# A change to a kernel

A Trainium2 kernel in raw Bass. Each change is traced through the code before it is run; then its result is given, and at the end why.

## The inputs

From the reference program:

~~~python
D_MODEL = 2048
BATCH = 1
SEQ = 256
DEPTH = 1
DEC_BATCH = 8
DEC_SEQ = 8
PAST_LEN = 2048
PAGE_SIZE = 128
MIX_WIDTH = D_MODEL
POOL_WIDTH = MIX_WIDTH // 2
POOL_WINDOWS = (2, 4, 8, 16)
POOL_GROUPS = len(POOL_WINDOWS)
POOL_GROUP_DIM = POOL_WIDTH // POOL_GROUPS
POOL_CACHE = max(POOL_WINDOWS) - 1
HG_WIDTH = MIX_WIDTH - POOL_WIDTH
HG_HEAD_DIM = 128
HG_HEADS = HG_WIDTH // HG_HEAD_DIM
CHUNK = 16
D_FF = ((8 * D_MODEL // 3 + 255) // 256) * 256
IN_COLS = POOL_WIDTH + 4 * HG_WIDTH
EPS = 1e-6
kernel_name = "hybrid_pool_hgrn2_decode_step"
_drawn_inputs = setup_inputs
def setup_inputs(seed: int = 0) -> dict:
    key = jax.random.key(seed)
    ks = jax.random.split(key, 20)
    nrm = lambda k, s, sc: jax.random.normal(k, s, jnp.float32) * sc
    return {
        "x_prompt": nrm(ks[0], (BATCH, SEQ, D_MODEL), 1.0),
        "x_sample": nrm(ks[1], (DEC_BATCH, DEC_SEQ, D_MODEL), 1.0),
        "cache_pool": nrm(ks[2], (DEPTH, DEC_BATCH, POOL_CACHE, POOL_WIDTH), 1.0),
        "state_hgrn": nrm(ks[3], (DEPTH, DEC_BATCH, HG_HEADS, HG_HEAD_DIM, HG_HEAD_DIM), 0.3),
        "lb_param": nrm(ks[4], (DEPTH + 1, HG_WIDTH), 0.1),
        "norm1": 1.0 + nrm(ks[5], (DEPTH, D_MODEL), 0.02),
        "w_in": nrm(ks[6], (DEPTH, D_MODEL, IN_COLS), D_MODEL ** -0.5),
        "w_pool": nrm(ks[7], (DEPTH, POOL_GROUPS, POOL_GROUP_DIM, POOL_GROUP_DIM), POOL_GROUP_DIM ** -0.5),
        "pool_scale": 1.0 + nrm(ks[8], (DEPTH, POOL_WIDTH), 0.02),
        "hg_norm": 1.0 + nrm(ks[9], (DEPTH, HG_WIDTH), 0.02),
        "w_o": nrm(ks[10], (DEPTH, MIX_WIDTH, D_MODEL), MIX_WIDTH ** -0.5),
        "norm2": 1.0 + nrm(ks[11], (DEPTH, D_MODEL), 0.02),
        "w_gate": nrm(ks[12], (DEPTH, D_MODEL, D_FF), D_MODEL ** -0.5),
        "w_up": nrm(ks[13], (DEPTH, D_MODEL, D_FF), D_MODEL ** -0.5),
        "w_down": nrm(ks[14], (DEPTH, D_FF, D_MODEL), D_FF ** -0.5),
        "norm_f": 1.0 + nrm(ks[15], (D_MODEL,), 0.02),
    }
def setup_inputs(seed=0):
    import zlib
    import numpy as np
    out = dict(_drawn_inputs(seed))
    spreads = {}
    factors = {'pool_scale': 5.481, 'hg_norm': 7.692, 'norm2': 4.665, 'norm_f': 2.739}
    for name, (base, spread) in spreads.items():
        noise = np.random.default_rng([zlib.crc32(name.encode()), seed]).standard_normal(out[name].shape)
        drawn = base * np.exp(spread * noise) if base else spread * noise
        out[name] = __import__('jax').numpy.asarray(drawn.astype(out[name].dtype))
    for name, factor in factors.items():
        out[name] = (out[name] * factor).astype(out[name].dtype)
    return out
~~~

## The kernel

This version passes the check below. Parts that the changes do not touch are left out, as marked.

~~~python
from contextlib import ExitStack
import concourse.bass as bass
from concourse import mybir
F32 = mybir.dt.float32
F32R = mybir.dt.float32r
BF16 = mybir.dt.bfloat16
U32 = mybir.dt.uint32
ALU = mybir.AluOpType
ACT = mybir.ActivationFunctionType
MUL, ADD, SUB = ALU.mult, ALU.add, ALU.subtract
P = 128
D = 2048
# ... lines 13 to 15 left out
TP, NB, TS = 256, 8, 8
NS = NB * TS
HB, HS = NB // 2, NS // 2
N = TP + NS
CH = 128
NC = TP // CH
# ... lines 22 to 26 left out
HEADS = 8
# ... lines 28 to 32 left out
LP, LS = 7, 3
# ... lines 34 to 38 left out
C_MS = C_MP + LP * P
C_BM = C_MS + LS * (NS // 2)
# ... lines 41 to 48 left out
QSTEP = 32
# ... lines 50 to 52 left out
def constant_table(np):
# ... lines 54 to 57 left out
    for level in range(LP):
        half, size = 2 ** level, 2 ** (level + 1)
        t = np.array([t for t in range(CH) if t % size >= half])[None, :]
        m = ((s // size == t // size) & (s % size < half)).astype(np.float32)
        for ch in range(NC):
            c[:, C_MP + level * P + ch * 64:C_MP + level * P + ch * 64 + 64] = m[::-1] if ch else m
        if level < LS:
            c[:NS, C_MS + level * 32:C_MS + level * 32 + 32] = m[:NS, :32]
    for b in range(HB):
        for copy in range(3):
            c[copy * HS + b * TS:copy * HS + (b + 1) * TS, C_BM + b] = 1
    for g, w in enumerate(WINDOWS):
        c[:, C_IC + 16 * g:C_IC + 16 * g + 16] = 1 / np.minimum(np.arange(16) + 1, w).astype(np.float32)
    return c
def hybrid_kernel(nc, x_prompt, x_sample, cache_pool, state_hgrn, lb_param, norm1, w_in, w_pool, pool_scale,
# ... lines 73 to 81 left out
    with ctx:
# ... lines 83 to 100 left out
        v_rep = keep("v_rep", [P, 6 * HS])
# ... lines 102 to 127 left out
        zq, ga = region(early, [(n, [P, N], F32) for n in ("zq", "ga")])
        tl = region(early, [(f"t{l}", [P, (N if l <= LS else TP) // 2 ** (l + 1), 4], F32) for l in range(LP + 1)])
        qr = region(early, [(f"qr{l}", [P, N if l <= LS else TP], F32) for l in range(LP + 1)])
        kx0, kp = region(early, [("kx0", [P, N], F32), ("kp", [P, TP], F32)])
        km = region(early, [(f"km{l}", [P, CH], F32) for l in range(LP)])
        ks = [kx0[:, TP:N]] + [t[:, :] for t in region(early, [(f"ks{l}", [P, NS], F32) for l in range(1, LS + 1)])]
# ... lines 134 to 143 left out
        sc, scs = region(late, [("sc", [P, NC, CH], F32), ("scs", [P, P], F32)])
        s0, sn = region(late, [("s0", [P, NB, P], F32), ("sn", [P, NB, P], F32)])
        k3, v3 = region(late, [("k3", [P, 2, P], F32R), ("v3", [3 * HS, 2, P], F32R)])
# ... lines 147 to 151 left out
        bank = [ctx.enter_context(nc.psum_tensor(f"bank{i}", [P, 512], F32)) for i in range(8)]
        zb, (SA, SB, SC, TV, TK, OT) = bank[:2], bank[2:]
        ident = cst[:, C_ID:C_ID + P]
        def pcol(name, i):
            at = 0
            for n, r in PARAMS:
                if n == name:
                    return par[:, bass.ds(i + at, 1)]
                at += r
# ... lines 161 to 169 left out
        fill_done, par_t, par_ready, lb_max, lb_exp, lb_ready = (
            sem(n) for n in ("fill_done", "par_t", "par_ready", "lb_max", "lb_exp", "lb_ready"))
# ... lines 172 to 185 left out
            sem(n) for n in ("v_tr", "k_tr", "vt_ready", "kt_ready", "vm_ready", "sc_mm", "sc_put", "put_go"))
        v_thrice, k_thrice, v3_lo, k3_lo = (sem(n) for n in ("v_thrice", "k_thrice", "v3_lo", "k3_lo"))
        st_mm, s1_ready, s2_ready, s2_stored, sdec_ready, sn_mm, sn_ready, sn_stored = (
            sem(n) for n in ("st_mm", "s1_ready", "s2_ready", "s2_stored", "sdec_ready", "sn_mm", "sn_ready", "sn_stored"))
        o_mm, o_squared, o_std, o_rec, o_scaled, o_back, o_kept = (
            sem(n) for n in ("o_mm", "o_squared", "o_std", "o_rec", "o_scaled", "o_back", "o_kept"))
        g_act, gated, gm_hi, gm_lo, oss_fill, qm_zero = (
            sem(n) for n in ("g_act", "gated", "gm_hi", "gm_lo", "oss_fill", "qm_zero"))
        x1_sq, x1_acc, h2_hi, h2_lo = (sem(n) for n in ("x1_sq", "x1_acc", "h2_hi", "h2_lo"))
        gate_act, hid_ready, hid_hi, hid_lo = (
            sem(n) for n in ("gate_act", "hid_ready", "hid_hi", "hid_lo"))
        x2_scaled, x2_sq, x2_acc, last_sq, y_tr, y_copied, y_rec, y_scaled_a, y_scaled_v = (
            sem(n) for n in ("x2_scaled", "x2_sq", "x2_acc", "last_sq", "y_tr", "y_copied", "y_rec", "y_scaled_a",
                             "y_scaled_v"))
        block = ctx.enter_context(nc.Block())
        def after(eng, semaphore, value):
            if not isinstance(value, int) or value > 0:
                eng.wait_ge(semaphore, value)
        AHEAD = 3
        def thrice(rep, src):
            return (rep[:, 0:6 * HS].rearrange("p (i c t) -> p i c t", i=2, c=3),
                    src.rearrange("p (i t) -> p i t", i=2).unsqueeze(2).to_broadcast([P, 2, 3, HS]))
        HALF = ((0, 8), (8, 16))
        def first_raw(quarter):
            both = raw[:, :, :].rearrange("p s x -> p (s x)")[:, 2 * quarter * QD:2 * (quarter + 1) * QD]
            return both.rearrange("p (k u c) -> p k u c", u=2, c=P)
        def side_by_side(w, quarter):
            return w[:, :, quarter * QD:(quarter + 1) * QD].rearrange("p u (k c) -> p k u c", c=P)
        QUARTERS = ((0, 4), (4, 8), (8, 12), (12, 16))
        HALF_D = ((0, 8), (8, KB))
        Y_DVE = ((0, slice(0, 512)), (0, slice(512, 1024)), (1, slice(0, 1024)), (1, slice(1024, D)), (2, slice(0, D)))
        Y_ACT = ((0, slice(1024, D)),)
        def blocks_of(ap, level, n):
            return ap[:, 0:n].rearrange("p (m a j) -> p m a j", a=2, j=2 ** level)
        def times(level, n, lo, t0=0):
            m, m0 = n // 2 ** (level + 1), t0 // 2 ** (level + 1)
            return tl[level][:, m0:m0 + m, lo:lo + 2].unsqueeze(3).to_broadcast([P, m, 2, 2 ** level])
        def prod_in(level, which):
            m = (N if level < LS else TP) // 2 ** (level + 1)
            return tl[level][:, 0:m, which:which + 1].rearrange("p (m a) q -> p m (a q)", a=2)
        def second_turned(ap):
            return ap[:, CH:TP][:, ::-1]
        def half_of(ap, level, a):
            return ap.rearrange("p (m a j) -> p m a j", a=2, j=2 ** level)[:, :, a, :]
        def spaced(ap):
            return ap.rearrange("p (g t) -> p g t", t=HS)[:, :, 0:2 * TS]
        def spaced_half(ap, level):
            return spaced(ap).rearrange("p g (m a j) -> p g m a j", a=2, j=2 ** level)[:, :, :, 1, :]
        def grouped(ap, level):
            return ap.rearrange("p (g m j) -> p g m j", g=NB // 2, j=2 ** level)
# ... lines 236 to 241 stand in the diff
            at = 0
            for name, rows in PARAMS:
                if (name, rows) in some:
                    src = param_of[name]
                    src = src.rearrange("(r p) -> r p", p=P) if name == "norm_f" else src.rearrange("l (r p) -> (l r) p", p=P)
                    eng.dma_start(prow[at:at + rows, :], src).then_inc(signal, 16)
                at += rows
        def load_x(eng, quarter, i):
            cols = slice(quarter * QD, (quarter + 1) * QD)
            rows, src = (P, x_prompt[0, i * P:(i + 1) * P, cols]) if i < 2 else (NS, x_sample.rearrange("b t d -> (b t) d")[:, cols])
            eng.dma_start(xt[0:rows, i, cols], src).then_inc(x_loaded[quarter][i], 16)
        @block.sync
        def _(sp):
            def load(n, par_, view, tiles, col):
                after(sp, lo_ready, 2 * n - 6)
                k0, nk = tiles
                sp.dma_start(raw[:, par_, 0:nk * P].rearrange("p (k c) -> p k c", c=P),
                             view[:, bass.ds(k0, nk), bass.ds(col, P)]).then_inc(raw_loaded[par_], 16)
            sp.dma_start(cst[:, C_ID:C_ID + P], consts[:, C_ID:C_ID + P]).then_inc(ident_loaded, 16)
            def first_weights(quarter):
                k0, k1 = QUARTERS[quarter]
                sp.dma_start(raw[:, :, :].rearrange("p s x -> p (s x)").rearrange("p (k c) -> p k c", c=2 * P)[:, k0:k1, :],
                             win_v[:, k0:k1, 0:2 * P]).then_inc(w_first[quarter], 16)
            for quarter in range(4):
                load_x(sp, quarter, 0)
                if quarter >= 2:
                    load_x(sp, quarter, 1)
                first_weights(quarter)
            load_params(sp, PARAMS[1:], par_loaded)
            sp.wait_ge(first_lo, 2)
            sp.dma_start(raw[:, 0, :].rearrange("p (k c) -> p k c", c=P), win_v[:, :, 2 * P:3 * P]).then_inc(w2_loaded, 16)
            sp.dma_start(cache_t[:, :], cache_pool[0].rearrange("b t c -> (b t) c")).then_inc(cache_loaded, 16)
            sp.wait_ge(first_lo, 4)
            sp.dma_start(raw[:, 1, :].rearrange("p (k c) -> p k c", c=P), win_v[:, :, 3 * P:4 * P]).then_inc(w3_loaded, 16)
            sp.dma_start(cst[:, C_AI:C_END], consts[:, C_AI:C_END]).then_inc(masks_loaded, 16)
            sp.dma_start(wp[:, :, :, :], w_pool[0].rearrange("g (k p) d -> p g k d", p=P)).then_inc(wp_loaded, 16)
            with sp.Fori(2, (H0 // 2)) as i:
                for k in range(2):
                    load(2 * i + k, k, win_v, (0, KD), (2 * i + k) * P)
            with sp.Fori(0, EARLY) as h:
                for j, part in enumerate((2, 1, 3, 4)):
                    load(H0 + 4 * h + j, j % 2, win_v, (0, KD), part * PW + h * P)
            for h in range(EARLY, HEADS):
                for j, part in enumerate((2, 1, 3)):
                    n = L0 + 3 * (h - EARLY) + j
                    load(n, n % 2, win_v, (0, KD), part * PW + h * P)
            for g in range(EARLY, HEADS):
                n = G0 + g - EARLY
                load(n, n % 2, win_v, (0, KD), 4 * PW + g * P)
            with sp.Fori(0, KD // 2) as i:
                for k in range(2):
                    load(O0 + 2 * i + k, k, wo_v, (0, KD), (2 * i + k) * P)
            with sp.Fori(0, BLOCKS) as b:
                with sp.Fori(0, KB) as j:
                    for k, view in enumerate((wg_v, wu_v)):
# ... lines 297 to 300 left out
            for i, (t, cols) in enumerate(Y_DVE):
                dst = y_prompt[0, t * P:(t + 1) * P, cols] if t < 2 else y_sample.rearrange("b t d -> (b t) d")[:, cols]
                sp.wait_ge(y_scaled_v, i + 1)
                sp.dma_start(dst, yt[0:(P if t < 2 else NS), t, cols]).then_inc(out_done, 16)
# ... lines 305 to 308 left out
        def _(pe):
            def unit(n, par_, rhs, halves=HALF, between=(None, None), tile_wait=None,
# ... lines 311 to 313 left out
                for p, (k0, k1) in enumerate(halves):
# ... lines 315 to 317 left out
                        if tile_wait is not None:
                            tile_wait(k)
                        r_hi, r_lo = rhs(k)
                        cols = slice(k * P, (k + 1) * P)
                        out = (zb[par_] if own_bank is None else own_bank)[:, 0:N]
                        pe.matmul(out, whi[:, par_, cols], r_hi, start=(k == 0), stop=False)
                        pe.matmul(out, whi[:, par_, cols], r_lo, start=False, stop=False)
                        last = pe.matmul(out, wlo[:, par_, cols], r_hi, start=False, stop=(k == last_k))
                        if k == k1 - 1:
                            last.then_inc(piece_used, 1)
                        if after_tile is not None:
                            after_tile(k)
                    if between[p] is not None:
                        between[p]()
            def a_rhs(k):
                return a_hi[:, k, :], a_lo[:, k, :]
            def m_rhs(k):
                if k < HEADS:
                    return bp_hi[:, k, :], bp_lo[:, k, :]
                return bh_hi[:, k - HEADS, :], bh_lo[:, k - HEADS, :]
            def h_rhs(k):
                return h_hi[:, k, :], h_lo[:, k, :]
            def token_stats(out_bank, parts, which, signal):
                for i, (t0, t1) in enumerate(((0, P), (P, TP), (TP, N))):
                    for src in parts:
                        last = pe.matmul(out_bank[0:t1 - t0, i:i + 1], src[:, t0:t1], meanc[:, which:which + 1],
                                         start=src is parts[0], stop=src is parts[-1])
                last.then_inc(signal, 1)
            def to_all(out_bank, signal):
                pe.matmul(out_bank[:, 0:TP].rearrange("p (c t) -> p c t", c=2)[:, 0, :], ones[:, :], dg[:, 0:P],
                          start=True, stop=True)
                pe.matmul(out_bank[:, P:TP], ones[:, :], dg[:, P:TP], start=True, stop=True)
                pe.matmul(out_bank[:, TP:N], ones[0:NS, :], dg[0:NS, TP:N], start=True, stop=True).then_inc(signal, 1)
            def x_transposes(k):
                if k % 4 == 0:
                    for i in range(3):
                        pe.wait_ge(x_loaded[k // 4][i], 16)
                b4 = (SA, SB, SC, TV)[k % 4]
                if k >= 4:
                    pe.wait_ge((xres_act, alo_ready)[k % 2], (k // 2 - 1, k - 3)[k % 2])
                for i in range(2):
                    pe.transpose(b4[:, i * P:(i + 1) * P], xt[:, i, k * P:(k + 1) * P], ident)
                pe.transpose(b4[:, TP:TP + P], xt[:, 2, k * P:(k + 1) * P], ident).then_inc(xt_t, 1)
            def keep_busy(count):
                for _ in range(count):
                    pe.matmul(OT[:, :].rearrange("p (a b) -> p a b", b=P), ones[:, :],
                              ones[:, :].unsqueeze(1).to_broadcast([P, 4, P]), start=True, stop=True)
            pe.wait_ge(fill_done, 1)
            keep_busy(2)
            pe.wait_ge(ident_loaded, 16)
            pe.wait_ge(norm1_loaded, 16)
            pe.transpose(TK[:, 0:KD], prow[0:KD, :], ident[0:KD, 0:KD]).then_inc(par_t, 1)
            keep_busy(5)
            pe.wait_ge(x_pad, 1)
            for k in range(AHEAD):
                x_transposes(k)
            for k in range(KD):
                if k + AHEAD < KD:
                    x_transposes(k + AHEAD)
                pe.wait_ge(ahi_ready, k + 1)
                pe.wait_ge(alo_ready, k + 1)
                cols = slice(k * P, (k + 1) * P)
                if k % 4 == 0:
                    pe.wait_ge(first_hi, k // 4 + 1)
                    pe.wait_ge(first_lo, k // 4 + 1)
                for u in range(2):
                    out = zb[u][:, 0:N]
                    pe.matmul(out, whi[:, u, cols], a_hi[:, k, :], start=(k == 0), stop=False)
                    pe.matmul(out, whi[:, u, cols], a_lo[:, k, :], start=False, stop=False)
                    last = pe.matmul(out, wlo[:, u, cols], a_hi[:, k, :], start=False, stop=(k == KD - 1))
                    if u == 0 and k == HALF[0][1] - 1:
                        last.then_inc(piece_used, 1)
                    if k == KD - 1:
                        last.then_inc(piece_used, 1 + u)
            pe.wait_ge(par_loaded, 16 * (len(PARAMS) - 1))
            pe.transpose(TK[:, P:P + n_par], prow, ident[0:n_par, 0:n_par]).then_inc(par_t, 1)
            def rms_first():
                pe.wait_ge(fill_done, 3)
                pe.wait_ge(rms_diag, 1)
                to_all(TK, rms_bcast)
            def cache_tiles(g):
                pe.wait_ge(cache_loaded, 16)
                after(pe, cache_in, g)
                for c in range(2):
                    cols = slice((2 * g + c) * P, (2 * g + c + 1) * P)
                    last = pe.transpose(OT[:, c * P:c * P + NB * CACHE], cache_t[:, cols],
                                        ident[0:NB * CACHE, 0:NB * CACHE])
                last.then_inc(cache_tr, 1)
            def pool_states(g):
                pe.wait_ge(tails_ready, g + 1)
                after(pe, st_copied, g)
                for c in range(2):
                    pe.transpose(TK[0:NB * CACHE, c * P:(c + 1) * P], tails[:, c, 0:NB * CACHE], ident)
                    last = pe.transpose(TK[0:CACHE, TP + c * P:TP + (c + 1) * P], tails[:, c, NB * CACHE:], ident)
                last.then_inc(st_tr, 1)
            def pool_product(g):
                pe.wait_ge(wp_loaded, 16)
                pe.wait_ge(pooled_ready, g + 1)
                for ct, bk in enumerate((SA, SB)):
                    if g >= 1:
                        pe.wait_ge(mp_lo_s, 2 * (g - 1) + ct + 1)
                    for kc in range(2):
                        last = pe.matmul(bk[:, 0:N], wp[:, g, kc, ct * P:(ct + 1) * P], pooled[:, kc, :],
                                         start=(kc == 0), stop=(kc == 1))
                    last.then_inc(pool_mm, 1)
            def spread_rms(k):
                if k == 3:
                    rms_first()
            def fourth_mid():
                cache_tiles(2)
                pool_states(0)
            def fourth_end():
                pool_states(1)
                pool_product(0)
            def sixth_mid():
                cache_tiles(3)
                pool_states(2)
            unit(U0 + 2, 0, a_rhs, between=(lambda: cache_tiles(0), None), own_bank=SC, read=0)
            unit(U0 + 3, 1, a_rhs, between=(None, lambda: cache_tiles(1)), after_tile=spread_rms, own_bank=TV, read=0)
            unit(U0 + 4, 0, a_rhs, between=(fourth_mid, fourth_end), read=1)
            unit(U0 + 5, 1, a_rhs, between=(None, lambda: pool_product(1)), read=2)
            unit(U0 + 6, 0, a_rhs, between=(sixth_mid, None))
            unit(U0 + 7, 1, a_rhs, between=(None, lambda: pool_product(2)))
            def sample_thrice(bk, rep):
                for i in range(2):
                    last = pe.transpose(bk[0:3 * HS, TP + i * P:TP + (i + 1) * P], rep[:, i * 3 * HS:(i + 1) * 3 * HS],
                                        ident)
                return last
            def rec_scores(r, n):
                pe.wait_ge(kx_ready, (LP + 1) * (r + 1))
                pe.wait_ge(k_thrice, r + 1)
                after(pe, k3_lo, r)
                pe.transpose(TK[:, 0:P], kp[:, 0:CH], ident)
                pe.transpose(TK[:, P:TP], kp[:, CH:TP], ident)
                sample_thrice(TK, k_rep).then_inc(k_tr, 1)
                pe.wait_ge(mp_lo_s, HEADS)
                pe.wait_ge(q_ready, r + 1)
                pe.wait_ge(qr_ready, (LP + 1) * (r + 1))
# ... lines 456 to 472 stand in the diff
                last.then_inc(sc_mm, 1)
                pe.wait_ge(unit_read, n)
                pe.wait_ge(v_thrice, r + 1)
                pe.transpose(TV[:, 0:P], vv[:, 0:P], ident)
                pe.transpose(TV[:, P:TP], vv[:, P:TP], ident)
                sample_thrice(TV, v_rep).then_inc(v_tr, 1)
            def rec_s0(r):
                pe.wait_ge(s0_loaded, 16 * (r + 1))
                pe.wait_ge(qm_ready, r + 1)
                out = OT[:, TP:TP + P]
                for i in range(2):
                    for j in range(NB // 2):
                        b = 2 * j + i
                        at = QSTEP * b - TS * i
                        last = pe.matmul(out[j * HS:(j + 1) * HS, :], qm[:, at:at + HS], s0[:, b, :], start=False,
                                         stop=(i == 1))
                last.then_inc(o_mm, 1)
            def rec_state(r):
                pe.wait_ge(vt_ready, r + 1)
                pe.wait_ge(kt_ready, r + 1)
                pe.wait_ge(sc_put, PUTS * r + LP - 4)
                for c in range(NC):
                    last = pe.matmul(SC[:, c * P:(c + 1) * P], kt[:, c, :], vt[:, c, :], start=True, stop=True)
                last.then_inc(st_mm, 1)
            def rec_out(r):
                if isinstance(r, int) and r > EARLY:
                    pe.wait_ge(o_kept, r - EARLY)
                else:
                    after(pe, gated, r)
                pe.wait_ge(s1_ready, r + 1)
                pe.wait_ge(sc_put, PUTS * (r + 1))
                pe.matmul(OT[:, 0:P], sc[:, 0, :], vt[:, 0, :], start=True, stop=True)
                pe.matmul(OT[:, P:TP], sc[:, 1, :], vt[:, 1, :], start=True, stop=False)
                pe.matmul(OT[:, P:TP], qr[LP][:, CH:TP], s1[:, :], start=False, stop=True)
                pe.matmul(OT[:, TP:TP + P], scs[:, :], vt[:, 2, :], start=True, stop=False)
                rec_s0(r)
                pe.wait_ge(vm_ready, r + 1)
                pe.wait_ge(k3_lo, r + 1)
                for i, bk in enumerate((SA, SB)):
                    last = pe.matmul(bk[:, :].rearrange("p (b v) -> p b v", v=P), k3[:, i, :], vm[:, i, :, :],
                                     start=True, stop=True)
                last.then_inc(sn_mm, 1)
            def rec_back(r):
                pe.wait_ge(o_scaled, r + 1)
                pe.transpose(OT[:, 0:P], tm[:, 0, :], ident)
                pe.transpose(OT[:, P:TP], tm[:, 1, :], ident)
                pe.transpose(OT[:, TP:TP + P], tm[:, 2, :], ident).then_inc(o_back, 1)
            def scored(n, par_, r):
                unit(n, par_, a_rhs, between=(lambda: rec_scores(r, n), lambda: rec_state(r)))
            def put_out(n, par_, r):
# ... lines 523 to 571 left out
            def ffn(b, first, final):
# ... lines 573 to 586 left out
                def y_tiles(j, par_):
                    def go():
                        pe.wait_ge(x2_scaled, j + 1)
                        after(pe, y_copied, j - 1)
                        bk = (SA, SB)[par_]
                        for i, (t0, t1) in enumerate(((0, P), (P, TP), (TP, N))):
                            last = pe.transpose(bk[0:t1 - t0, i * P:(i + 1) * P], x2g[:, par_, t0:t1], ident)
# ... lines 594 to 614 left out
        def _(act):
            def split_hi(n, par_, halves=HALF):
                act.wait_ge(raw_loaded[par_], 8 * (n - par_) - 16)
                for p, tiles in enumerate(halves):
# ... lines 619 to 629 left out
            act.wait_ge(fill_done, 3)
            act.activation(warm[:, 0:1], epst[:, 0:1], ACT.Sqrt)
            squares = [0]
            def square(half, i):
                rows, at = (P if i < 2 else NS), 2 * i + half
                for quarter in range(2 * half, 2 * half + 2):
# ... lines 636 to 638 left out
                act.activation(junk[0:rows, :], xt[0:rows, i, half * HD:(half + 1) * HD], ACT.Square,
                               accum_out=stat[0:rows, at:at + 1]).then_inc(ss_ready, 1)
# ... lines 641 to 645 left out
            for k in range(KD):
                act.wait_ge(xt_t, k + 1)
                bk = (SA, SB, SC, TV)[k % 4]
                act.activation(a_hi[:, k, :], bk[:, 0:N], ACT.Copy, scale=pcol("norm1", k)).then_inc(ahi_ready, 1)
                if k % 2 == 0:
                    act.activation(x1[:, k, :], bk[:, 0:N], ACT.Copy).then_inc(xres_act, 1)
# ... lines 652 to 696 left out
            def pool_hi(g):
                for ct, bk in enumerate((SA, SB)):
                    j = 2 * g + ct
                    act.wait_ge(pool_mm, j + 1)
                    act.activation(bp_hi[:, j, :], bk[:, 0:N], ACT.Copy, scale=pcol("pool_scale", j)).then_inc(mp_hi_s, 1)
# ... lines 702 to 719 left out
            def forget(h, n):
# ... lines 721 to 725 left out
                act.activation(tl[0][:, :, 1:3], zf[:, :].rearrange("p (m a) -> p m a", a=2), ACT.Identity,
                               bias=lbt[:, 3, bass.ds(h, 1)], scale=lbt[:, 5, bass.ds(h, 1)]).then_inc(f_ready, 1)
            def silu_q(h, n):
                act.wait_ge(unit_read, n + 1)
                act.activation(zq[:, :], zq[:, :], ACT.Silu).then_inc(q_ready, 1)
# ... lines 731 to 734 left out
            def rec_tokens(r):
# ... lines 736 to 738 left out
                act.activation(k3[0:3 * HS, :, :], TK[0:3 * HS, TP:TP + 2 * P].rearrange("p (i v) -> p i v", i=2), ACT.Copy)\
# ... lines 740 to 742 left out
                for i in range(2):
                    rows = slice(i * HS, (i + 1) * HS)
                    act.activation(vt[rows, 2, :], TV[rows, TP + i * P:TP + (i + 1) * P], ACT.Copy)
                act.activation(v3[:, :, :], TV[0:3 * HS, TP:TP + 2 * P].rearrange("p (i v) -> p i v", i=2), ACT.Copy)\
# ... lines 747 to 771 left out
            def load_s0(h):
                act.wait_ge(o_mm, h)
                act.wait_ge(sdec_ready, h)
                act.dma_start(s0[:, :, :], state_hgrn[0, :, bass.ds(h, 1), :, :].rearrange("b o k v -> k (b o) v"))\
                   .then_inc(s0_loaded, 16)
            def rec_stores(r):
                act.wait_ge(s2_ready, r + 1)
                act.dma_start(hgrn_prompt[0, 0, bass.ds(r, 1), :, :].rearrange("o k v -> k (o v)"), s2[:, :])\
                   .then_inc(s2_stored, 16)
                act.wait_ge(sn_ready, r + 1)
                act.dma_start(hgrn_sample[0, :, bass.ds(r, 1), :, :].rearrange("b o k v -> k (b o) v"), sn[:, :, :])\
# ... lines 783 to 863 left out
            def ffn(b, first, final):
# ... lines 865 to 870 left out
                if first:
# ... lines 872 to 874 left out
                    act.activation(stat[0:NS, 8:9], TV[0:NS, 2:3], ACT.Identity, bias=epst[0:NS, 0:1])
                    act.activation(stat[:, 0:2], TV[:, 0:2], ACT.Sqrt, bias=epst[:, 0:1])
                    act.activation(stat[0:NS, 2:3], TV[0:NS, 2:3], ACT.Sqrt, bias=epst[0:NS, 0:1]).then_inc(rms_std, 1)
# ... lines 878 to 889 left out
                def y_copy(j, par_):
                    act.wait_ge(y_tr, j + 1)
                    bk = (SA, SB)[par_]
                    act.activation(yt[:, 0:2, bass.ds(j * P, P)], bk[:, 0:TP].rearrange("p (c v) -> p c v", c=2),
                                   ACT.Copy)
                    act.activation(yt[0:NS, 2, bass.ds(j * P, P)], bk[0:NS, TP:TP + P], ACT.Copy).then_inc(y_copied, 1)
# ... lines 896 to 901 left out
                else:
# ... lines 903 to 916 left out
                    y_part(KD - 2, 0)
                    y_copy(KD - 3, 1)
                    y_part(KD - 1, 1)
                    y_copy(KD - 2, 0)
                    act.wait_ge(stat_mm, 2)
                    act.activation(stat[:, 0:2], TV[:, 0:2], ACT.Sqrt, bias=epst[:, 0:1])
                    act.activation(stat[0:NS, 2:3], TV[0:NS, 2:3], ACT.Sqrt, bias=epst[0:NS, 0:1])
                    act.activation(stat[:, 6:8], TV[:, 0:2], ACT.Identity, bias=epst[:, 0:1])
                    act.activation(stat[0:NS, 8:9], TV[0:NS, 2:3], ACT.Identity, bias=epst[0:NS, 0:1])\
                       .then_inc(rms_std, 1)
                    y_copy(KD - 1, 1)
            ffn(0, True, False)
            with act.Fori(1, BLOCKS - 1) as b:
                ffn(b, False, False)
            ffn(BLOCKS - 1, False, True)
            act.wait_ge(y_rec, 2)
            act.wait_ge(y_copied, KD)
            for i, (t, cols) in enumerate(Y_ACT):
                act.activation(yt[:, t, cols], yt[:, t, cols], ACT.Copy, scale=stat[:, 9 + t:10 + t]).then_inc(y_scaled_a, 1)
                act.wait_ge(y_scaled_a, i + 1)
                act.dma_start(y_prompt[0, t * P:(t + 1) * P, cols], yt[:, t, cols]).then_inc(out_done, 16)
        @block.vector
        def _(dve):
            links = [0]
            def link(ins):
                links[0] += 1
                ins.then_inc(dve_link, 1)
                dve.wait_ge(dve_link, links[0])
            def split_lo(n, par_, halves=HALF):
                for p, tiles in enumerate(halves):
                    lo_piece(n, par_, p, tiles)
            def lo_piece(n, par_, p, tiles):
                dve.wait_ge(hi_ready, 2 * n + p - 3)
                cols = slice(tiles[0] * P, tiles[1] * P)
                dve.tensor_tensor(wlo[:, par_, cols], raw[:, par_, cols], whi[:, par_, cols].bitcast(F32), SUB)\
                   .then_inc(lo_ready, 1)
            def done(n):
                dve.wait_ge(piece_used, 2 * n + 2)
            def scaled(n, par_, out):
                done(n)
                return dve.tensor_tensor(out, zb[par_][:, 0:N], rbc[:, :], MUL)
            def turned(n, par_):
                done(n)
                z = zb[par_]
                dve.tensor_tensor(vv[:, 0:CH], z[:, 0:CH], rbc[:, 0:CH], MUL)
                dve.tensor_tensor(second_turned(vv), z[:, CH:TP], rbc[:, CH:TP], MUL)
                return dve.tensor_tensor(vv[:, TP:N], z[:, TP:N], rbc[:, TP:N], MUL)
            def split_rest(out_lo, src, out_hi):
                return dve.tensor_tensor(out_lo, src, out_hi.bitcast(F32), SUB)
            dve.memset(ones[:, :], 1.0).then_inc(fill_done, 1)
            dve.memset(meanc[:, 0:1], 1.0 / D)
# ... lines 968 to 973 stand in the diff
            dve.wait_ge(par_ready, 1)
            def lower_bound_max():
                dve.wait_ge(par_t, 2)
                dve.tensor_copy(par[:, KD:n_par], TK[:, P + KD:P + n_par]).then_inc(par_ready, 1)
                dve.wait_ge(par_ready, 2)
                lb0 = 3 * KD
                rows = par[:, lb0:lb0 + 2 * HEADS].rearrange("p (r h) -> p r h", r=2)
                link(dve.tensor_tensor(lbt[:, 0, :], rows[:, 0, :], rows[:, 1, :], ALU.max))
                dve.tensor_tensor(lbt[:, 1, :], rows[:, 0, :], lbt[:, 0, :], SUB)
                dve.tensor_tensor(lbt[:, 2, :], rows[:, 1, :], lbt[:, 0, :], SUB).then_inc(lb_max, 1)
            def lower_bound():
                dve.wait_ge(lb_exp, 1)
                link(dve.tensor_tensor(lbt[:, 3, :], lbt[:, 1, :], lbt[:, 2, :], ADD))
                link(dve.reciprocal(lbt[:, 0, :], lbt[:, 3, :]))
                link(dve.tensor_tensor(lbt[:, 4, :], lbt[:, 1, :], lbt[:, 0, :], MUL))
                dve.tensor_scalar(lbt[:, 5, :], lbt[:, 4, :], -0.5, 0.5, MUL, ADD)
                dve.tensor_scalar(lbt[:, 3, :], lbt[:, 4, :], 0.5, 0.5, MUL, ADD).then_inc(lb_ready, 1)
            def first_piece(quarter):
                dve.wait_ge(first_hi, quarter + 1)
                dve.tensor_tensor(side_by_side(wlo, quarter), first_raw(quarter),
                                  side_by_side(whi, quarter).bitcast(F32), SUB).then_inc(first_lo, 1)
            first_piece(0)
            for k in range(KD):
                bk = (SA, SB, SC, TV)[k % 4]
                dve.wait_ge(ahi_ready, k + 1)
                if k % 2 == 1:
                    dve.tensor_copy(x1[:, k, :], bk[:, 0:N])
                else:
                    dve.wait_ge(xres_act, k // 2 + 1)
                src = (x1[:, k, :], bk[:, 0:N])[k % 2]
                dve.scalar_tensor_tensor(out=a_lo[:, k, :], in0=src, scalar=pcol("norm1", k),
                                         in1=a_hi[:, k, :].bitcast(F32), op0=MUL, op1=SUB).then_inc(alo_ready, 1)
                if k % 4 == 1 and k < 12:
                    first_piece(k // 4 + 1)
            lo_piece(2, 0, 0, HALF[0])
            lower_bound_max()
            lo_piece(2, 0, 1, HALF[1])
            lo_piece(3, 1, 0, HALF[0])
            dve.wait_ge(ss_ready, 6)
            ss = stat[:, 0:6].rearrange("p (i h) -> p i h", h=2)
            dve.tensor_tensor(stat[:, 6:9], ss[:, :, 0], ss[:, :, 1], ADD).then_inc(ss_ready, 1)
            def newton(y, mean, tmp):
                def step(ins):
                    newtons[0] = newtons[0] + 1
                    ins.then_inc(newton_step, 1)
                    dve.wait_ge(newton_step, newtons[0])
                step(dve.tensor_tensor(tmp, y, y, MUL))
                step(dve.tensor_tensor(tmp, tmp, mean, MUL))
                step(dve.tensor_scalar(tmp, tmp, -0.5, 1.5, MUL, ADD))
                step(dve.tensor_tensor(y, y, tmp, MUL))
            def diagonals(src, signal):
# ... lines 1025 to 1027 left out
                dve.tensor_scalar(dg[0:NS, TP:N], ident[0:NS, 0:NS], stat[0:NS, src + 2:src + 3], None, MUL)\
# ... lines 1029 to 1070 left out
            def pool_lo(g):
                for ct, bk in enumerate((SA, SB)):
                    j = 2 * g + ct
                    dve.wait_ge(mp_hi_s, j + 1)
                    dve.scalar_tensor_tensor(out=bp_lo[:, j, :], in0=bk[:, 0:N], scalar=pcol("pool_scale", j),
# ... lines 1076 to 1109 left out
            def queries(h):
                dve.wait_ge(q_ready, h + 1)
                after(dve, o_mm, h)
                dve.tensor_tensor(qr[0][:, :].rearrange("p (m a) -> p m a", a=2),
                                  zq[:, :].rearrange("p (m a) -> p m a", a=2), tl[0][:, :, 1:3], MUL)\
                   .then_inc(qr_ready, 1)
                for l in range(LP):
                    n = N if l < LS - 1 else TP
                    dve.wait_ge(qr_ready, (LP + 1) * h + l + 1)
                    if l == LS - 1:
                        dve.tensor_tensor(qm[:, :].rearrange("p (b t) -> p b t", t=QSTEP)[:, :, 0:TS]
                                          .rearrange("p b (a j) -> p b a j", a=2),
                                          blocks_of(qr[l][:, TP:N], l, NS), times(l, NS, 0, TP), MUL).then_inc(qm_ready, 1)
                    dve.tensor_tensor(blocks_of(qr[l + 1], l, n), blocks_of(qr[l], l, n), times(l, n, 0), MUL)\
                        .then_inc(qr_ready, 1)
            def mask(col, n, l, rows=P):
                m = cst[0:rows, col:col + n].bitcast(U32)
                return m.rearrange("p (m j) -> p m j", j=2 ** l)
            def rec_scores(r):
# ... lines 1129 to 1134 left out
                def put_level(bk, at_, l):
                    put(right_half(sc[:, :, :].rearrange("p c t -> p (c t)"), l), mask(C_MP + l * P, P, l),
                        bk[:, at_:at_ + P].rearrange("p (m j) -> p m j", j=2 ** l))
# ... lines 1138 to 1142 left out
                put(sc[:, :, :], cst[:, C_ID:C_ID + NC * P].bitcast(U32).rearrange("p (c t) -> p c t", c=NC),
                    SA[:, 0:TP].rearrange("p (c t) -> p c t", c=NC))
                put(spaced(scs[0:NS, :]), ident[0:NS, 0:NS].bitcast(U32).rearrange("p (g t) -> p g t", t=2 * TS),
                    SA[0:NS, TP:N].rearrange("p (g t) -> p g t", t=2 * TS))
                for l in range(LS):
                    at = C_MS + 32 * l
                    put(spaced_half(scs[0:NS, :], l), grouped(cst[0:NS, at:at + 32].bitcast(U32), l),
                        grouped(SA[0:NS, N + 32 * l:N + 32 * l + 32], l))
                dve.wait_ge(sc_mm, 3 * r + 3)
                for l in range(4):
                    put_level(SB, l * P, l)
            def rec_sample_lo(r):
                for rows, t3, bk, ready, signal in ((slice(2 * HS, 3 * HS), v3, TV, vt_ready, v3_lo),
                                                    (slice(HS, 2 * HS), k3, TK, kt_ready, k3_lo)):
                    dve.wait_ge(ready, r + 1)
                    split_rest(t3[rows, :, :], bk[rows, TP:TP + 2 * P].rearrange("p (i v) -> p i v", i=2),
                               t3[rows, :, :]).then_inc(signal, 1)
# ... lines 1160 to 1166 left out
            def rec_sample_state(r):
                dve.wait_ge(sn_mm, r + 1)
                dve.wait_ge(sdec_ready, r + 1)
                for i, bk in enumerate((SA, SB)):
                    part = sn[:, 4 * i:4 * i + 4, :]
                    last = dve.tensor_tensor(part, part, bk[:, :].rearrange("p (b v) -> p b v", v=P), ADD)
# ... lines 1173 to 1184 left out
            def rec_gate(r, src):
# ... lines 1186 to 1189 left out
                own = ga[:, TP:N].rearrange("p (g t) -> p g t", t=2 * TS)
                dve.scalar_tensor_tensor(out=own, in0=samples, scalar=pcol("hg_norm", r), in1=own,
# ... lines 1192 to 1200 left out
            def turn(n, h, r):
# ... lines 1202 to 1212 left out
                scaled(n + 1, 1, zq[:, :]).then_inc(unit_read, 1)
# ... lines 1214 to 1236 left out
            scaled(H0 + 1, 1, zq[:, :]).then_inc(unit_read, 1)
# ... lines 1238 to 1244 left out
            dve.memset(k3[3 * HS:P, :, :].bitcast(F32), 0.0)
            dve.memset(vm[3 * HS:P, :, :, :].bitcast(F32), 0.0)
# ... lines 1247 to 1255 left out
            for r in range(EARLY, HEADS - 1):
# ... lines 1257 to 1264 left out
                scaled(n + 1, 1 - a, zq[:, :]).then_inc(unit_read, 1)
# ... lines 1266 to 1360 left out
            for t, cols in Y_DVE:
                rows = P if t < 2 else NS
                dve.tensor_scalar(yt[0:rows, t, cols], yt[0:rows, t, cols], stat[0:rows, 3 + t:4 + t], None, MUL)\
                   .then_inc(y_scaled_v, 1)
        @block.gpsimd
        def _(pool):
            pool.memset(xt[NS:P, 2, :], 0.0).then_inc(x_pad, 1)
# ... lines 1368 to 1376 left out
            for g, w in enumerate(WINDOWS):
# ... lines 1378 to 1393 left out
            def rec_sample(r):
                pool.wait_ge(v3_lo, r + 1)
                after(pool, sn_mm, r)
                shape = [3 * HS, HB, P]
                for i in range(2):
                    last = pool.tensor_tensor(vm[0:3 * HS, i, :, :], v3[:, i:i + 1, :].bitcast(F32).to_broadcast(shape),
                                              cst[0:3 * HS, C_BM:C_BM + HB].unsqueeze(2).to_broadcast(shape), MUL)
                last.then_inc(vm_ready, 1)
            def keys(h):
# ... lines 1403 to 1405 left out
                spans = [(lambda ap: ap[:, 0:CH], 0, CH, 0), (second_turned, CH, CH, 1)]
                for part, t0, n in [s[:3] for s in spans] + [(lambda ap: ap[:, TP:N], TP, NS)]:
                    last = pool.tensor_tensor(part(kx0).rearrange("p (m a) -> p m a", a=2),
                                              ones[:, 0:1].unsqueeze(2).to_broadcast([P, n // 2, 2]),
                                              tl[0][:, t0 // 2:(t0 + n) // 2, 1:3], SUB)
                last.then_inc(kx_ready, 1)
                for l in range(LP):
                    src, m = (kp if l else kx0), CH // 2 ** (l + 1)
                    one = ones[:, 0:1].unsqueeze(2).unsqueeze(3).to_broadcast([P, NC, m, 2 ** l])
                    pool.wait_ge(kx_ready, (LP + 1) * h + l + 1)
                    pool.tensor_tensor(km[l][:, :].rearrange("p (m a j) -> p a m j", a=2, j=2 ** l),
# ... lines 1417 to 1420 left out
                    for part, t0, n, c in spans:
# ... lines 1422 to 1425 left out
                        else:
                            last = pool.tensor_tensor(blocks_of(part(kp), 0, CH), blocks_of(part(kx0), 0, CH),
                                                      times(0, CH, 2, t0), MUL)
                    if l < LS:
                        last = pool.tensor_tensor(blocks_of(ks[l + 1], l, NS), blocks_of(ks[l], l, NS),
                                                  times(l, NS, 2, TP), MUL)
                    last.then_inc(kx_ready, 1)
            def key_copies(h):
                pool.wait_ge(kx_ready, (LP + 1) * (h + 1))
                after(pool, k_tr, h)
                out, src = thrice(k_rep, ks[LS])
                one = ones[:, 0:2].unsqueeze(2).unsqueeze(3).to_broadcast([P, 2, 3, HS])
                pool.tensor_tensor(out, src, one, MUL).then_inc(k_thrice, 1)
            pool.wait_ge(fill_done, 3)
# ... lines 1440 to 1477 left out
def kernel(**inputs):
# ... lines 1479 to 1485 left out
    args += [nc.dram_tensor(f"out_{i}", s, F32, kind="ExternalOutput").ap() for i, s in enumerate(OUTS)]
# ... lines 1487 to 1489 left out
~~~

## The check

Each version is built for the chip and then run in the instruction-level simulator with its race detector on. The run must end, and the outputs must be finite and agree with the reference within bounds. A version can fail by a data race, a semaphore race, a deadlock, NaN or inf, wrong values, a read of memory that it has not written, or a refusal by the build. The simulator fills memory that was never written with NaN and refuses most reads of bytes that still belong to an earlier tile.

## Change 1, to the kernel above

~~~diff
--- before.py
+++ after.py
@@ -236,6 +236,14 @@
         def left_halves(ap, level):
             step = 2 ** (level + 1)
             return bass.AP(ap.tensor, ap.offset, [ap.ap[0], [CH + 2 ** level, NC], [step, CH // step], [1, 2 ** level]])
+        def facing(ap, level, j):
+            size = 2 ** (level + 1)
+            return bass.AP(ap.tensor, ap.offset + HS * j + 2 ** level,
+                           [ap.ap[0], [CH + HS * (CH // HS - 1 - 2 * j), NC], [size, HS // size], [1, 2 ** level]])
+        def facing_out(ap, level, j):
+            return bass.AP(ap.tensor, ap.offset + HS // 2 * j,
+                           [ap.ap[0], [(CH + HS * (CH // HS - 1 - 2 * j)) // 2, NC], [2 ** level, HS // 2 ** (level + 1)],
+                            [1, 2 ** level]])
         def right_half(ap, level):
             return ap.rearrange("p (m a j) -> p m a j", a=2, j=2 ** level)[:, :, 1, :]
         def load_params(eng, some, signal):
@@ -456,17 +464,38 @@
                 after(pe, s2_ready, r)
                 after(pe, sn_ready, r)
                 def level(bk, at, l):
-                    return pe.matmul(bk[:, at:at + P].rearrange("p (m j) -> p m j", j=2 ** l),
-                                     km[l][:, :], right_half(qr[l][:, 0:TP], l), start=True, stop=True)
+                    for j in range(CH // HS):
+                        keys_of = km[l][:, HS * j:HS * (j + 1)]
+                        rows = bk[HS * j:HS * (j + 1), at:at + P]
+                        if l < 5:
+                            last = pe.matmul(facing_out(rows, l, j), keys_of, facing(qr[l][:, 0:TP], l, j),
+                                             start=True, stop=True)
+                        else:
+                            c, half = (j % 2, 32) if l == 5 else (j // 2, 64)
+                            m = (j // 2 if c == 0 else 1 - j // 2) if l == 5 else 0
+                            t0 = c * CH + 2 * half * m + half
+                            at_ = c * 64 + half * m
+                            last = pe.matmul(rows[:, at_:at_ + half], keys_of, qr[l][:, t0:t0 + half],
+                                             start=True, stop=True)
+                    return last
                 for l in range(4, LP):
                     last = level(SC, (l - 4) * P, l)
                 last.then_inc(sc_mm, 1)
-                for c, own in enumerate((kx0[:, 0:CH], kx0[:, CH:TP])):
-                    pe.matmul(SA[:, c * CH:(c + 1) * CH], own, zq[:, c * CH:(c + 1) * CH], start=True, stop=True)
-                last = pe.matmul(SA[0:NS, TP:N], ks[0], zq[:, TP:N], start=True, stop=True)
+                for c in range(NC):
+                    for j in range(CH // HS):
+                        t0 = c * CH + HS * (CH // HS - 1 - j if c else j)
+                        pe.matmul(SA[HS * j:HS * (j + 1), t0:t0 + HS], kx0[:, c * CH + HS * j:c * CH + HS * (j + 1)],
+                                  zq[:, t0:t0 + HS], start=True, stop=True)
+                for i in range(2):
+                    t0 = TP + HS * i
+                    pe.matmul(SA[HS * i:HS * (i + 1), t0:t0 + HS], ks[0][:, HS * i:HS * (i + 1)],
+                              zq[:, t0:t0 + HS], start=True, stop=True)
                 for l in range(LS):
-                    last = pe.matmul(SA[0:NS, N + 32 * l:N + 32 * l + 32].rearrange("p (m j) -> p m j", j=2 ** l),
-                                     ks[l], right_half(qr[l][:, TP:N], l), start=True, stop=True)
+                    for i in range(2):
+                        t0, at = TP + HS * i, N + 32 * l + HS // 2 * i
+                        last = pe.matmul(SA[HS * i:HS * (i + 1), at:at + HS // 2].rearrange("p (m j) -> p m j", j=2 ** l),
+                                         ks[l][:, HS * i:HS * (i + 1)], right_half(qr[l][:, t0:t0 + HS], l),
+                                         start=True, stop=True)
                 last.then_inc(sc_mm, 1)
                 for l in range(4):
                     last = level(SB, l * P, l)
@@ -968,6 +997,8 @@
             dve.memset(meanc[:, 1:2], 1.0 / P)
             dve.memset(oss[:, :], 1.0)
             dve.memset(epst[:, :], EPS).then_inc(fill_done, 1)
+            dve.memset(SA[:, 3 * P:4 * P], 0.0)
+            dve.memset(SB[:, 3 * P:4 * P], 0.0)
             dve.memset(stat[:, :], 0.5).then_inc(fill_done, 1)
             dve.wait_ge(par_t, 1)
             dve.tensor_copy(par[:, 0:KD], TK[:, 0:KD]).then_inc(par_ready, 1)
~~~

### Trace

1. The hunks, in order.
- Two access-pattern helpers, `facing` and `facing_out`, are added. They give query columns of `qr` and output columns of a bank.
- `level` in PE's `rec_scores` becomes four 32-row products, one per `j`, into SC (l = 4..6) and SB (l = 0..3).
- The own products in SA and the sample products in SA[0:64] become 32-row diagonal blocks. `sc_mm` still gets three increments per head.
- On DVE, SA[:, 384:512] and SB[:, 384:512] are set to 0 between the second and third `fill_done` increments.

2. `facing`, chunk starts. Here HS=32, CH=128 and NC=2. Chunk 0 starts at 32j and the chunk step is 128+32(3-2j), so chunk 1 starts at 128+32(3-j).
- j=0: 0 and 224. j=1: 32 and 192. j=3: 96 and 128 (step 32).
- Keys of chunk 1 are turned: key row s is token 127-s, so rows 32j.. hold tokens of group 3-j. That is the group chosen.
- Blocks: level 0 gives size 2, 16 blocks, inner run 1, offset +1. Level 4 gives size 32, one block, run 16, offset +16. The last column for j=0, level 4 is 224+16+15=255, inside TP.

3. `facing_out`. The offset is 16j and the chunk step is 64+16(3-2j), so chunk 1 lands at 64+16(3-j).
- j=0: 0 and 112. j=3: 48 and 64.
- The old order, `right_half` of 256 tokens, puts token group g of chunk c at c*64+16g. The columns match, and each level stays in its 128 columns.
- Both operands have shape [.., 2, 32/size, 2^l], three free dimensions at most. `left_halves` already builds patterns the same way from `ap.tensor` and `ap.offset`.

4. Level 5, half=32, c=j%2.
- j=0: m=0, t0=32, at_=0. j=2: m=1, t0=96, at_=32.
- j=1 holds tokens 64..95 of chunk 1, a left half of block 1: m=1, t0=128+64+32=224, at_=96. j=3 holds tokens 0..31: m=0, t0=160, at_=64.

Level 6: j=0,1 give c=0, t0=64, at_=0. j=2,3 give c=1, t0=192, at_=64, with 64 columns. In chunk 1, rows 64..127 are tokens 63..0, the left half. All pairs that the mask `m` and `m[::-1]` keep are computed.

5. Own products. Chunk 0, j=2: keys 64..95, queries 64..95. Chunk 1, j=0: key rows are tokens 127..96, and t0=128+96=224. The anti-diagonal of row 0 is column 255, covered. j=3 gives t0=128, also covered.

6. Samples. i=0: rows 0:32, columns 256..287. i=1: rows 32:64, columns 288..319. With N=320, level l writes at 320+32l+16i. Level 2, i=1 writes columns 400..415. A sample has eight tokens, so no kept pair crosses a 32 boundary; `spaced_half` still gets all it needs.

7. Do the predicated copies read PSUM that was never written? `put_level` passes `bk[:, at_:at_+P]`, all 128 rows and columns, and the SA puts read [:, 0:256] and [0:64, 256:416].
- Start-up transposes write `b4[:, i * P:(i + 1) * P]` and `b4[:, TP:TP + P]`, that is columns 0..383 on 128 partitions of SA, SB, SC and TV.
- SC levels end at column 384. SB level 3 uses 384..511, and SA sample level 2 uses 384..415. Those two are exactly what the memsets cover.

Later heads find finite leftovers of `sn_mm` products there. The masks discard them.

8. Does `start=True` hurt? Per the Trainium skill's PSUM page, `first_mm` clears bits, not data, over the bank and the quadrants written. No group in SA, SB or SC is open across these products; each is a single `start=True, stop=True`. Unwritten columns remain readable.

9. Legality. Each output starts at partition 0, 32, 64 or 96 with 32 rows, and each is the F32 form already used by `rec_s0`, `out[j * HS:(j + 1) * HS, :]`. All contractions span 128 partitions, so there is one row tile. A DVE fp32 memset into PSUM is a 4-byte write, which is allowed.

10. Signals in `rec_scores`. The three `sc_mm` increments stay on the last product of SC, of SA and of SB. MATMULs complete in program order, so each covers its earlier column tiles. The waits ahead (`mp_lo_s`, `q_ready`, `qr_ready`, `s2_ready`, `sn_ready`) are untouched. `last` inside `level` is local and returned.

11. Is each new memset ordered against PE? PE passes `fill_done` at 1, then `ident_loaded`, `norm1_loaded`, `x_pad` and `x_loaded[0][i]`, then writes SA[:, 0:384] for k=0 and SB for k=1. The memset of SA comes after `fill_done` 2, and no printed wait of PE before k=0 implies it is done. The bytes are disjoint (384..511 against 0..383), but the bank is shared, and a collision in time would be an error by the skill's PSUM page.
- Memset timing: a few DVE fills precede these, each memset covers 128 columns, and DVE waits on nothing before them.
- PE timing: it needs x and identity DMAs of about 2 µs each at least, plus seven `keep_busy` products and a transpose.

An overlap is thus very unlikely, though no semaphore forbids it. Some x loads are issued in left-out lines.

12. Are the memset bytes themselves ordered before their next accesses? From k=4 on, PE waits for `xres_act` and `alo_ready`. DVE's later `alo_ready` work follows the memsets on its strict FIFO with completed increments between. The first score products come far later, behind `mp_lo_s`. DVE's own reads wait for `sc_mm`. The bytes are ordered.

13. Weighing. Column arithmetic, masks, coverage of stale columns and signals all hold. The riskiest new access is `dve.memset(SA[:, 3 * P:4 * P], 0.0)` beside the first x transposes. The bytes are disjoint and the timing is wide, but a detector that demands a semaphore order for each bank would report a race there. The forecast is a pass, with that bank conflict as the main alternative.

Verdict before the run: it passes the check (chance of passing: 66 in 100).

### Result

The version failed with a data race.

~~~text
PsumBankConflict: PSUM bank conflict (core 0): PE WRITE(bank2) and the earlier DVE WRITE(bank2) both use PSUM bank 2, partitions 0-31, and nothing orders them: the earlier instruction is DVE instruction #6 and engine PE is only synchronized with DVE instructions through #1.
Prior Instruction I-5401 : DVE Memset out=[dt.float32@bank2_set+384:[[512, 128], [1, 128]]] mode=Const constant=0 
Current Instruction I-345 :  PE Matmult wait:S[x_loaded02]>=16 out=[dt.float32@bank2_set:[[512, 128], [1, 128]]] in=[dt.float32@cst_set:[[1316, 128], [1, 128]], dt.float32@xt_set:[[6144, 128], [1, 128]]] start_tensor_calc=True stop_tensor_calc=True is_transpose=True tile_size=(128, 128) tile_position=(0, 0) 
~~~

## Trying a fix

Step 11 found it: bank2 is SA, DVE #6 is its added memset, and I-345 is the first x transpose. PE knows DVE only through #1, the `ones` fill. The SB memset has the same gap, so both must precede an increment that PE awaits.

~~~diff
--- before.py
+++ after.py
@@ -993,4 +993,6 @@
             def split_rest(out_lo, src, out_hi):
                 return dve.tensor_tensor(out_lo, src, out_hi.bitcast(F32), SUB)
+            dve.memset(SA[:, 3 * P:4 * P], 0.0)
+            dve.memset(SB[:, 3 * P:4 * P], 0.0)
             dve.memset(ones[:, :], 1.0).then_inc(fill_done, 1)
             dve.memset(meanc[:, 0:1], 1.0 / D)
@@ -998,6 +1000,4 @@
             dve.memset(oss[:, :], 1.0)
             dve.memset(epst[:, :], EPS).then_inc(fill_done, 1)
-            dve.memset(SA[:, 3 * P:4 * P], 0.0)
-            dve.memset(SB[:, 3 * P:4 * P], 0.0)
             dve.memset(stat[:, :], 0.5).then_inc(fill_done, 1)
             dve.wait_ge(par_t, 1)
~~~

Both memsets now precede the `ones` fill on DVE's in-order queue, and PE waits for that fill's increment before any product. The three `fill_done` increments and their order stay as they were, so no wait changes meaning. The zeros still cover columns 384 to 511 of SA and SB. The remaining risk is a fault that the early stop hid, in the 32-row products or in the reads of stale columns. Chance of passing: 83 in 100.

The patched version passed the check.

The run confirms that the patched program passes with both fills in place; it was not run on a chip. The patch cures the fault: both bank fills now precede the increment that PE already awaits, and no wait is added. The first `keep_busy` products now also stand behind the two fills. A wait of PE for `fill_done` at 3 before `x_transposes` would serve too.

## Why change 1 failed

The deciding rule is per bank and quadrant, not per address. It is stated by the message and by the Trainium skill's PSUM page, which says to guard PSUM with semaphores by bank × quadrant. Before the change, none of DVE's printed start-up fills wrote a PSUM bank, so PE's single early wait on DVE was enough there. The waits for DMAs and for `x_pad` order no DVE fill.

On a chip, simultaneous accesses would raise `PSUM_COLLISION` even at disjoint columns. The x loads and `keep_busy` products make overlap unlikely, yet nothing forbids it.

The trace in hindsight. Step 11 reached the exact pair and said "no printed wait of PE before k=0 implies it is done". It then excused the pair with "An overlap is thus very unlikely", and step 13 forecast a pass. Step 13's claim that the signals "all hold" is false for the two fills, which no signal ordered before PE's first writes to their banks. Step 13 named a detector that demands a semaphore order for each bank, but left unsettled whether the check judges order or elapsed time. The check names a race detector and lists a data race among the failures.

Step 12's "The bytes are ordered" holds for columns 384..511, but it does not help, since the conflict is over the bank.

Step 7 says the memsets cover "exactly" the stale columns. For SA the level 2 read ends at column 415 while the fill runs to 511; this is harmless.

Step 11 named SA and wrote of SB only as the next transpose target. The patched version orders both fills.

To carry over. When a change adds an engine's access to a PSUM bank, check the nearest accesses of each other engine to the same bank and quadrant, before it and after it. Semaphore waits must imply that the earlier of the two is complete before the later one starts. Disjoint columns and a long DMA delay are not such a wait.
